# A change to a kernel

A Trainium2 kernel in raw Bass. Each change is traced through the code before it is run; then its result is given, and at the end why.

## The inputs

From the reference program:

~~~python
D_MODEL = 1024
BATCH = 1
SEQ = 512
DEPTH = 1
DEC_BATCH = 8
DEC_SEQ = 4
PAST_LEN = 4096
PAGE_SIZE = 128
SC_DIM = D_MODEL
SC_CONV_W = 3
SSD_EXPAND = 2
SSD_INNER = SSD_EXPAND * D_MODEL
SSD_HEADDIM = 64
SSD_HEADS = SSD_INNER // SSD_HEADDIM
SSD_GROUPS = 4
SSD_STATE = 128
SSD_CONV_W = 4
SSD_CONV_DIM = SSD_INNER + 2 * SSD_GROUPS * SSD_STATE
SSD_CHUNK = 128
MEM_LEN = 256
MEM_HEADS = 4
MEM_HEAD_DIM = D_MODEL // MEM_HEADS
MEM_DIM = MEM_HEADS * MEM_HEAD_DIM
N_BRANCHES = 3
IN_SIZES = (SC_DIM, SC_DIM, SC_DIM, SSD_INNER, SSD_CONV_DIM, SSD_HEADS, MEM_DIM, N_BRANCHES * D_MODEL)
IN_PROJ_DIM = 3 * SC_DIM + SSD_INNER + SSD_CONV_DIM + SSD_HEADS + MEM_DIM + N_BRANCHES * D_MODEL
N_EXP_GROUPS = 4
EXP_PER_GROUP = 8
N_EXPERTS = N_EXP_GROUPS * EXP_PER_GROUP
EXP_TOPK = 2
EXP_FF = 512
MOE_BLOCK = 128
ALPHA = (2 * DEPTH) ** 0.25
BETA = (8 * DEPTH) ** -0.25
LN_EPS = 1e-5
RMS_EPS = 1e-6
kernel_name = "hybrid_sconv_ssd_memxattn_hiermoe_deepnorm_step"
~~~

## The kernel

This version passes the check below. Parts that the changes do not touch are left out, as marked.

~~~python
from contextlib import ExitStack, contextmanager
import concourse.bass as bass
from concourse import mybir
F32 = mybir.dt.float32
F32R = mybir.dt.float32r
I32 = mybir.dt.int32
U32 = mybir.dt.uint32
ALU = mybir.AluOpType
ACT = mybir.ActivationFunctionType
AX = mybir.AxisListType
ds = bass.ds
P = 128
D = 1024
KT = D // P
SEQ, NSEQ, LS = 512, 8, 4
SAMP = NSEQ * LS
T = SEQ + SAMP
HT = T // 2
TT = -(-T // P)
TPAD = TT * P
INNER, HEADS, HD, GROUPS, NS = 2048, 32, 64, 4, 128
HG = HEADS // GROUPS
GT = HG * HD // P
XT = INNER // P
CT = XT + 2 * GROUPS
CHUNKS = SEQ // P
MEM, MH, MHD = 256, 4, 256
NG, EPG, NE, FF = 4, 8, 32, 512
ALPHA = 2.0 ** 0.25
LN_EPS, RMS_EPS = 1e-5, 1e-6
SLAB = 1024
RING = 4
TMP = 576
UP3, UP4 = SEQ + 2 + NSEQ * (LS + 2), SEQ + 3 + NSEQ * (LS + 3)
N_X, N_S, N_Z, N_B, N_A, N_KV, N_M, N_O = 24, 32, 16, 24, 16, 16, 16, 8
DENSE = N_X + N_S + N_Z + N_B + N_A + N_KV + N_M + N_O
STEPS = GROUPS * CHUNKS
# ... lines 38 to 41 left out
ESLAB = 12
ERAW, ESPL = 12, 4
NB = NE + 1
OV0 = DENSE + NB * ESLAB
# ... lines 46 to 53 stand in the diff
    def done(self, ins):
        ins.then_inc(self.sem, 1)
        self.n += 1
        return ins
    def sync(self):
        self.eng.wait_ge(self.sem, self.n + self.shift)
    @contextmanager
    def loop(self, times, steps):
        start = self.n
        with self.eng.Fori(0, times) as i:
            self.shift = i * steps
            yield i
        assert self.n - start == steps, (self.n - start, steps)
        self.shift, self.n = 0, start + times * steps
def build(nc, A):
    with ExitStack() as ctx:
        at = [nc.sbuf_base + 31 & ~31]
        def place(name, shape, dt=F32, base=None):
            size = 4
            for s in shape[1:]:
                size *= s
            size = size + 31 & ~31
            where = at[0] if base is None else base
            if base is None:
                at[0] += size
            assert where + size <= nc.sbuf_usable_end, (name, where + size - nc.sbuf_usable_end)
            return nc.alloc_sbuf_tensor_at(name, shape, dt, offset=where)
# ... lines 81 to 84 left out
        def sem(name):
            return ctx.enter_context(nc.semaphore(name))
        ps = ctx.enter_context(nc.psum_tensor("ps", [P, 8, 512], F32))
        cst = place("cst", [P, CW])
# ... lines 89 to 91 left out
        acs_tok = place("acs_tok", [P, TT, HEADS])
        dte_tok = place("dte_tok", [P, TT, HEADS])
        dec = place("dec", [P, CHUNKS, HEADS])
        decs = place("decs", [P, NSEQ, HEADS])
        small = place("small", [P, 48])
# ... lines 97 to 99 left out
        normw = place("normw", [P, XT])
# ... lines 101 to 104 left out
        xh = place("xh", [P, KT, T], F32R, r_x)
        xl = place("xl", [P, KT, T], F32R, r_x + KT * T * 4)
        tmp_at = at[0]
        tmp = place("tmp", [P, RING, TMP])
# ... lines 109 to 111 left out
        r_m = region(KT * T * 4)
        merged = place("merged", [P, KT, T], F32, r_m)
        hT = place("hT", [P, 2, HG * HD], F32, r_m)
        bc = place("bc", [P, 2, HG, P], F32, r_m + 8192)
        r_v = at[0]
# ... lines 117 to 125 stand in the diff
        cvnew = place("cvnew", [P, CT, NSEQ + 1, 3], F32, t0 + 2304)
        xraw = place("xraw", [P, KT, TPAD], F32, r_m)
        wdt = place("wdt", [P, KT, HEADS], F32, t0 + 4896)
# ... lines 129 to 132 left out
        s0 = t0
        Ef = place("Ef", [P, 2, GT, P], F32, s0)
        xdt = place("xdt", [P, HG * HD], F32, s0 + 4096)
        xdtd = place("xdtd", [P, HG * HD], F32, s0 + 6144)
        btok = place("btok", [P, NS], F32, s0 + 8192)
# ... lines 138 to 163 stand in the diff
        mv = place("mv", [P, 2, D], F32, r_t)
        mmh = place("mmh", [P, KT, MEM], F32R, r_t + 8192)
        mml = place("mml", [P, KT, MEM], F32R, r_t + 16384)
# ... lines 167 to 223 left out
        x_in = [sem(f"x_in{i}") for i in range(4)]
        raw_in = [sem(f"raw_in{i}") for i in range(RING)]
        w_hi = sem("w_hi")
        w_lo = sem("w_lo")
        w_free = sem("w_free")
        evac = sem("evac")
        tmp_free = sem("tmp_free")
        dve_c, pool_c = sem("dve_c"), sem("pool_c")
        x_hi, x_lo = sem("x_hi"), sem("x_lo")
        dt_mm, dt_v, dt_a, acs_st = sem("dt_mm"), sem("dt_v"), sem("dt_a"), sem("acs_st")
        pads, silu_done = sem("pads"), sem("silu_done")
        bc_in, ef_in = [sem(f"bc_in{i}") for i in range(2)], [sem(f"ef_in{i}") for i in range(2)]
        pe_a, pe_b, seg, mexp, mready, xdtd_ready, grp_done = (
# ... lines 237 to 248 stand in the diff
                 "g_in0 g_in1 sc_out0 sc_out1 cur cur_ov fin_in0 fin_in1 gate_v gd_a f_mm f_v f_a f_sd f_p f_st ov_p on").split()
        Z = {n_: sem("z_" + n_) for n_ in names}
        eraw_in = [sem(f"eraw_in{i}") for i in range(ERAW)]
        S0, U0, n, u = {}, {}, 0, 0
        for name, slabs, units in (("X", N_X, 24), ("S", N_S, 32), ("Z", N_Z, 16), ("B", N_B, 16), ("A", N_A, 16),
                                   ("KV", N_KV, 0), ("M", N_M, 16), ("O", N_O, 0)):
            S0[name], U0[name] = n, u
            n, u = n + slabs, u + units
# ... lines 257 to 262 stand in the diff
            return 16 * (b // RING + 1) if i is None else i * (16 * k // RING) + 16 * (b // RING + 1)
        def prompt_sample(flat, pad):
            w = LS + pad
# ... lines 266 to 270 left out
        def _(sp_):
            def load(b, i=None, k=0):
                sp_.wait_ge(w_lo, ix(b + 1, i, k))
                src = A["slabs"][b] if i is None else A["slabs"][ds(ix(b, i, k), 1)].rearrange("o p n -> p (o n)")
                sp_.dma_start(raw[:, b % RING], src).then_inc(raw_in[b % RING], 16)
# ... lines 276 to 290 left out
            sp_.dma_start(cst[:], A["cst"]).then_inc(in_sem["cst"], 16)
            sp_.dma_start(wsc[:], A["wsc"]).then_inc(in_sem["conv"], 16)
            sp_.dma_start(sprev[:], A["sprev"]).then_inc(in_sem["conv"], 16)
            sp_.dma_start(normw[:], A["normw"]).then_inc(in_sem["norm"], 16)
# ... lines 295 to 312 left out
            def load_ef(it):
                g, c = divmod(it, CHUNKS)
                e = g * (CHUNKS - 1) + c - 1
                cols = A["acs"][HG * g:HG * g + HG, c * P:c * P + P].rearrange("(t two) l -> two t l", two=2)
                for half in range(2):
                    sp_.dma_start(Ef[HD * half:HD * half + HD, e % 2], cols[half].partition_broadcast(HD)).then_inc(ef_in[e % 2], 16)
            def spill(j):
# ... lines 320 to 328 left out
            for it in range(STEPS):
                b = S0["S"] + 2 * it
                if it + 2 < STEPS:
                    sp_.wait_ge(mexp, it + 1)
# ... lines 333 to 339 left out
                if it + 2 < STEPS and (it + 2) % CHUNKS:
                    sp_.wait_ge(grp_done, it + 1)
                    load_ef(it + 2)
                load(b + RING + 1)
# ... lines 344 to 372 stand in the diff
            sp_.dma_start(al[:].bitcast(F32), A["ald"].rearrange("k p t -> p k t")).then_inc(Z["a_in"], 16)
            sp_.dma_start(memraw[:], A["memT"]).then_inc(Z["mem_in"], 16)
            stream(S0["A"] + RING, N_A + N_KV, 4)
            sp_.wait_ge(Z["kv_a"], 1)
            sp_.dma_start(A["mk"].rearrange("(m p) d -> p m d", p=P), mk[:]).then_inc(stored, 16)
            sp_.wait_ge(Z["kv_a"], 2)
# ... lines 379 to 384 left out
            sp_.wait_ge(w_free, RING + S0["O"])
# ... lines 386 to 435 left out
            def rows(ap, t):
# ... lines 437 to 451 left out
        def _(pe):
            pe.sem_inc(w_free, RING)
            def slab_unit(b, ub, sh, sl, i=None, k=0, ku=0, first=True, last=True, koff=0):
                pe.wait_ge(w_lo, ix(b + RING + 1, i, k))
                if first:
                    pe.wait_ge(evac, ix(ub + 1, i, ku))
                s = b % RING
                for kk in range(KT):
                    col = slice(kk * P, kk * P + P)
                    for m, (w, x) in enumerate(((wh, sh), (wh, sl), (wl, sh))):
                        for half in range(2):
                            r = nc.tensor.matmul(ps[:, 2 * (ub % 2) + half, 0:HT], w[:, s, col],
                                                 x[:, koff + kk, half * HT:half * HT + HT],
                                                 start=first and kk == 0 and m == 0,
                                                 stop=last and kk == KT - 1 and m == 2)
                r.then_inc(w_free, 1)
# ... lines 468 to 488 left out
            pe.wait_ge(in_sem["cst"], 16)
# ... lines 490 to 513 left out
            for it in range(STEPS):
                g, c = divmod(it, CHUNKS)
                b, u, at_ = S0["S"] + 2 * it, U0["S"] + 2 * it, slice(c * P, c * P + P)
# ... lines 517 to 529 left out
                pe.wait_ge(mready, it + 1)
                pe.wait_ge(btok_ready, it + 1)
                for h in range(HG):
                    nc.tensor.matmul(ps[HD * (h % 2):HD * (h % 2) + HD, 6, (h // 2) * P:(h // 2) * P + P],
                                     xdt[:, h * HD:h * HD + HD], Mt[:, it % 2, h], start=True, stop=True)
# ... lines 535 to 588 stand in the diff
                        pe.wait_ge(Z["a_in"], 32)
                    src = (ah, al) if m >= 2 else (xh, xl)
                    slab_unit(S0["A"] + m, U0["A"] + m, *src, i, 4, 4)
            pe.wait_ge(evac, 2 + U0["M"])
            pe.wait_ge(Z["mem_lo"], 1)
            for what in range(2):
                if what:
                    pe.wait_ge(Z["kv_a"], 1)
# ... lines 597 to 817 left out
        def _(act):
            act.sem_inc(evac, 2)
            def split(b, i=None, k=0):
                act.wait_ge(raw_in[b % RING], fills(b, i, k))
                act.wait_ge(w_free, ix(b + 1, i, k))
                nc.scalar.activation(wh[:, b % RING], raw[:, b % RING], ACT.Copy).then_inc(w_hi, 1)
            def pair(ub):
                return ps[:, 2 * (ub % 2):2 * (ub % 2) + 2, 0:HT]
            def take(b, ub, i=None, k=0, ku=0):
                act.wait_ge(w_free, ix(b + RING + 1, i, k))
                act.wait_ge(tmp_free, ix(ub + 1, i, ku))
            def evacuate(b, ub, func, i=None, k=0, ku=0):
                take(b, ub, i, k, ku)
                nc.scalar.activation(tmp[:, ub % RING, 0:T].rearrange("p (h t) -> p h t", h=2), pair(ub), func).then_inc(evac, 1)
# ... lines 832 to 839 left out
            def conv_in(m, dst, first, i=None):
# ... lines 841 to 848 left out
                row = cv[:, m % 2]
# ... lines 850 to 875 left out
            def decays(it):
# ... lines 877 to 884 left out
                for h in range(HG):
                    r = nc.scalar.activation(Mt[:, it % 2, h], bc[:, it % 2, h], ACT.Relu, scale=-1.0,
                                             bias=acs_tok[:, c, g * HG + h:g * HG + h + 1])
# ... lines 888 to 912 left out
            for it in range(STEPS):
                b, k, r = S0["S"] + 2 * it, it // 4, 2 * (it % 4)
                act.wait_ge(pe_a, it + 1)
                nc.scalar.activation(btok[:], ps[:, 6, 0:P], ACT.Copy).then_inc(btok_ready, 1)
# ... lines 917 to 925 left out
                evacuate_s(r + 1, k)
                if it % 4 == 1:
# ... lines 928 to 965 stand in the diff
                split(b + 2)
                if m == 7:
                    act.wait_ge(Z["mem_in"], 16)
                    nc.scalar.activation(mmh[:], memraw[:], ACT.Copy).then_inc(Z["mem_hi"], 1)
            for what in range(2):
                for kk in range(KT):
                    split(S0["KV"] + KT * what + kk + 2)
                act.wait_ge(w_free, RING + S0["KV"] + KT * (what + 1))
                if what:
                    act.wait_ge(Z["mem_lo"], 1)
                for m in range(2):
                    r = nc.scalar.activation((mk, mv)[what][:, m].rearrange("p (h n) -> p h n", h=2), ps[:, 2 * m:2 * m + 2, :], ACT.Copy)
                r.then_inc(Z["kv_a"], 1)
# ... lines 979 to 982 left out
            def softmax(it):
# ... lines 984 to 986 left out
                nc.scalar.activation(prob[:, it % 2], ps[:, 4 + it % 2, 0:MEM], ACT.Exp, bias=stat[:, 1, it:it + 1],
                                     scale=MHD ** -0.5, accum_out=stat[:, 2, it:it + 1]).then_inc(Z["sm_exp"], 1)
# ... lines 989 to 1096 left out
            last = DENSE + KT + ESLAB * (NE - 1)
# ... lines 1098 to 1126 left out
        def _(pool):
            pool.wait_ge(in_sem["conv"], 64)
            with pool.Fori(0, CT // 4) as i:
                for m in range(4):
# ... lines 1131 to 1134 left out
                    pool.wait_ge(tmp_free, ix(m + 1, i, 4))
                    nc.gpsimd.tensor_copy(seqs[:, :, 0:3], cvprev[:, tile].rearrange("p o b l -> p (o b) l"))
                    nc.gpsimd.memset(slot[:, 0:3], 0.0).then_inc(pads, 1)
                    pool.wait_ge(evac, ix(m + 3, i, 4))
# ... lines 1139 to 1173 stand in the diff
            p_.sync()
            pool.dma_start(A["vtab"].rearrange("(b s) o -> b (s o)", s=P), vinit[:]).then_inc(Z["tab_st"], 16)
            pool.wait_ge(w_free, RING + DENSE)
# ... lines 1177 to 1197 left out
                pool.sem_inc(Z["on"], 1)
# ... lines 1199 to 1207 left out
                pool.sem_inc(Z["on"], 1)
# ... lines 1209 to 1232 left out
                    pool.sem_inc(Z["on"], 1)
# ... lines 1234 to 1240 left out
                    pool.sem_inc(Z["on"], 1)
# ... lines 1242 to 1250 left out
        def _(dve):
# ... lines 1252 to 1256 left out
            def low(b, i=None, k=0):
                dve.wait_ge(w_hi, ix(b + 1, i, k))
                s = b % RING
                v.tensor_tensor(wl[:, s], raw[:, s], wh[:, s].bitcast(F32), ALU.subtract).then_inc(w_lo, 1)
# ... lines 1261 to 1273 left out
                dve.wait_ge(in_sem["cst"], 16)
# ... lines 1275 to 1338 left out
            def conv_a(j):
# ... lines 1340 to 1345 left out
                row, w_ = vrow[:, 0:n_], lambda k: wsc[:, j, k:k + 1]
# ... lines 1347 to 1359 left out
            def product_a(j):
                ub = triple(j)[2]
                t_, w = tmp[:, ub % RING], LS + 2
# ... lines 1363 to 1373 left out
            for it in range(STEPS):
                g, c = divmod(it, CHUNKS)
                s, b, k, at_ = it % 2, S0["S"] + 2 * it, it // 4, slice(c * P, c * P + P)
                of8 = lambda t_: t_[:, c, g * HG:g * HG + HG].unsqueeze(2).to_broadcast([P, HG, HD])
# ... lines 1378 to 1392 left out
                tiles, h3 = xs[:, g * GT:g * GT + GT, at_], as8(hT[:, g % 2])
                intra = ps[:, 6, :].rearrange("p (j t) -> p j t", j=GT)
                if c:
# ... lines 1396 to 1404 left out
                    v.tensor_tensor(h3, h3, as8(ps[:, 4, :]), ALU.add).then_inc(grp_done, 1)
                else:
# ... lines 1407 to 1411 left out
                    v.tensor_copy(h3, as8(ps[:, 4, :])).then_inc(grp_done, 1)
                low(b + 3)
                if it % 4 == 1:
                    product_a(2 * k)
                if it % 4 == 2:
                    conv_a(2 * k + 1)
# ... lines 1418 to 1496 stand in the diff
                if m % 4 >= 2:
                    dve.wait_ge(evac, u + 3)
                    g_, y_ = tmp[:, m % 4 - 2, 0:T], tmp[:, m % 4, 0:T]
# ... lines 1500 to 1503 left out
                if m % 4 == 3:
                    c_.sync()
                    dve.sem_inc(tmp_free, 4)
                if m == 8:
                    dve.wait_ge(Z["mem_hi"], 1)
                    v.tensor_tensor(mml[:], memraw[:], mmh[:].bitcast(F32), ALU.subtract).then_inc(Z["mem_lo"], 1)
# ... lines 1510 to 1512 left out
            v.tensor_copy(mkT[:].rearrange("p (a f) m -> p a (f m)", a=4), ps[:, 4:8, :]).then_inc(Z["mkT_v"], 1)
# ... lines 1514 to 1564 left out
            for t in range(TT):
                n = min(P, T - t * P)
                row = x1[0:n, t, 0:512]
# ... lines 1568 to 1687 left out
            def h_low(n_, i=None, k=0):
                dve.wait_ge(Z["hT_hi"], ix(n_ + 1, i, k))
                v.tensor_tensor(hTl[:].rearrange("p k q -> p (k q)"), ps[:, 4, :], hTh[:].rearrange("p k q -> p (k q)").bitcast(F32),
                                ALU.subtract).then_inc(Z["hT_lo"], 1)
            def y_out(n_, s, bend, i=None, k=0, kb=0, fill=None):
                dve.wait_ge(w_free, ix(RING + bend + 1, i, kb))
                if fill is not None or n_ >= 2:
                    dve.wait_ge(Z[f"sc_out{s}"], fill if fill is not None else ix(16 * (n_ // 2), i, 16))
                v.tensor_copy(yb[:, s, 512:1024], ps[:, 6, :]).then_inc(Z["y_ev1"], 1)
            for b in range(3):
# ... lines 1698 to 1704 stand in the diff
                elow(DENSE + b)
            hidden(0)
# ... lines 1707 to 1724 left out
            last = DENSE + KT + ESLAB * (NE - 1)
# ... lines 1726 to 1769 left out
def kernel(**inputs):
# ... lines 1771 to 1773 left out
    I = {k: np.asarray(v)[0] if np.asarray(v).ndim and k not in ("x_prompt", "x_sample", "mem_prompt") else np.asarray(v)
# ... lines 1775 to 1778 left out
    def cols(w):
        return w.reshape(w.shape[0] // P, P, *w.shape[1:]).transpose(1, 0, *range(2, w.ndim + 1))
    w = I["w_in"]
    o_b, o_c, o_x, o_z = 0, D, 2 * D, 3 * D
# ... lines 1783 to 1785 left out
    o_g = o_q + D
    def pick(a, m):
        return tiles(w[:, a:a + m])
    def mix(*lists):
        return [t for group in zip(*lists) for t in group]
    b_in = [tiles(I["w_ssd_out"][h * D:(h + 1) * D]) for h in range(2)]
# ... lines 1792 to 1794 left out
    scanned, gated = [], []
    for k in range(0, KT, 2):
# ... lines 1797 to 1803 stand in the diff
    x = np.concatenate([I["x_prompt"].reshape(SEQ, D), I["x_sample"].reshape(SAMP, D), np.zeros((TPAD - T, D), np.float32)])
    conv = lambda a: np.concatenate([a[..., INNER:], a[..., :INNER]], -1)
    tri = np.triu(np.ones((P, P), np.float32))
    same = np.kron(np.eye(NSEQ, dtype=np.float32), np.ones((LS, LS), np.float32))
    cst = np.zeros((P, CW), np.float32)
    cst[:, C_ID:C_ID + P] = np.eye(P)
    cst[:, C_TRI:C_TRI + P] = tri
# ... lines 1811 to 1816 stand in the diff
    cst[:, C_IOTA:C_IOTA + NE] = NE - np.arange(NE)
    cst[:, C_E128:C_E128 + NE] = P * np.arange(NE)
# ... lines 1819 to 1840 left out
    A, arrays = {}, {}
    for name, a in ins.items():
        arrays["in_" + name] = np.ascontiguousarray(a)
        A[name] = nc.dram_tensor("in_" + name, a.shape, mybir.dt.from_np(a.dtype), kind="ExternalInput").ap()
    for name, shape in SHAPES.items():
        A[name] = nc.dram_tensor("out_" + name, shape, F32, kind="ExternalOutput").ap()
    A["acs"] = nc.dram_tensor("acs_dram", (HEADS, T), F32).ap()
# ... lines 1848 to 1865 left out
~~~

## The check

Each version is built for the chip and then run in the instruction-level simulator with its race detector on. The run must end, and the outputs must be finite and agree with the reference within bounds. A version can fail by a data race, a semaphore race, a deadlock, NaN or inf, wrong values, a read of memory that it has not written, or a refusal by the build. The simulator fills memory that was never written with NaN and refuses most reads of bytes that still belong to an earlier tile.

## Change 1, to the kernel above

~~~diff
--- before.py
+++ after.py
@@ -46,8 +46,8 @@
 SKIP = 1 << 20
 C_ID, C_TRI, C_STRI, C_SUF, C_ONE = 0, 128, 256, 384, 512
 C_STRIS, C_SUFS, C_BM, C_IOTA, C_E128, C_TOK, C_G = 640, 672, 704, 712, 744, 776, 786
-C_OB, C_VAL = 790, 798
-CW = 800
+C_OB, C_VAL, C_MEAN = 790, 798, 800
+CW = 928
 class Count:
     def __init__(self, eng, sem):
         self.eng, self.sem, self.n, self.shift = eng, sem, 0, 0
@@ -117,9 +117,9 @@
         at[0] += KT * T * 4
         r_hi = region(XT * T * 4)
         xs = place("xs", [P, XT, T], F32, r_hi)
-        yh = place("yh", [P, XT, T], F32R, r_hi)
+        yl = place("yl", [P, XT, T], F32R, r_hi)
         r_t = at[0]
-        yl = place("yl", [P, XT, T], F32R, r_t)
+        yh = place("yh", [P, XT, T], F32R, r_t)
         BC = place("BC", [P, 2 * GROUPS, T], F32, r_t)
         t0 = r_t + 2 * GROUPS * T * 4
         cvprev = place("cvprev", [P, CT, NSEQ, 3], F32, t0)
@@ -138,26 +138,24 @@
         cbm = place("cbm", [P, P], F32, s0 + 8704)
         Mt = place("Mt", [P, 2, HG, P], F32, s0 + 9216)
         yt = place("yt", [P, GT, P], F32, s0 + 17408)
-        stg_s = place("stg_s", [P, GT + 1, SAMP], F32, s0)
-        M_s = place("M_s", [SAMP, HG, SAMP], F32, s0 + 1280)
-        bc_s = place("bc_s", [SAMP, HEADS, SAMP], F32, s0 + 3328)
-        xdt_s = place("xdt_s", [SAMP, HG * HD], F32, s0 + 7424)
-        E_s = place("E_s", [P, XT, SAMP], F32, s0 + 9472)
-        cbm_s = place("cbm_s", [SAMP, SAMP], F32, s0 + 11520)
-        xdtd_s = place("xdtd_s", [SAMP, GROUPS, HG * HD], F32, s0 + 11776)
-        btok_s = place("btok_s", [SAMP, GROUPS * NS], F32, s0 + 19968)
-        btok_m = place("btok_m", [SAMP, 2, GROUPS * NS], F32, s0)
-        ysb = place("ysb", [P, XT, SAMP], F32, s0 + 4096)
-        scr = place("scr", [P, XT, SAMP], F32, s0 + 7424)
+        ssum = place("ssum", [P, GROUPS, T], F32, r_t)
+        xdtd_s = place("xdtd_s", [SAMP, GROUPS, HG * HD], F32, r_t + 4 * GROUPS * T)
+        M_s = place("M_s", [SAMP, HEADS, SAMP], F32, s0)
+        E_s = place("E_s", [P, XT, SAMP], F32, s0 + 4096)
+        xdt_s = place("xdt_s", [SAMP, HG * HD], F32, s0 + 6144)
+        btok_s = place("btok_s", [SAMP, GROUPS * NS], F32, s0 + 8192)
+        btok_m = place("btok_m", [SAMP, 2, GROUPS * NS], F32, s0 + 10240)
+        cbm_s = place("cbm_s", [SAMP, SAMP], F32, s0 + 14336)
+        BCs = place("BCs", [P, 2 * GROUPS, SAMP], F32, s0 + 14464)
+        zs = place("zs", [P, XT, SAMP], F32, s0 + 15488)
+        ysb = place("ysb", [P, XT, SAMP], F32, s0 + 17536)
         hs = [place(f"hs{i}", [P, HEADS * HD], F32, r_m + 8192 * i) for i in range(2)]
         at[0] = s0 + 20480
         up = place("up", [P, UP3])
+        scr = place("scr", [P, XT, SAMP], F32, s0 + 20480)
         vrow = place("vrow", [P, UP3], F32, r_m + 4096)
         cv = place("cv", [P, 2, TMP], F32, r_v + 3072)
-        sq = place("sq", [P, GT, T], F32, r_m)
-        yn = place("yn", [P, 2, T], F32, r_m + 4 * GT * T)
-        ssum = place("ssum", [P, T], F32, r_m + 4 * (GT + 2) * T)
-        rst = place("rst", [P, T], F32, r_m + 4 * (GT + 3) * T)
+        rst = place("rst", [P, GROUPS, T], F32, tmp_at)
         ah = place("ah", [P, KT, T], F32R, r_hi)
         al = place("al", [P, KT, T], F32R, r_hi + 4 * KT * T)
         memraw = place("memraw", [P, KT, MEM], F32, r_t)
@@ -237,12 +235,12 @@
             sem("pe_a"), sem("pe_b"), sem("seg"), sem("mexp"), sem("mready"), sem("xdtd_ready"), sem("grp_done"))
         btok_ready = sem("btok_ready")
         stored = sem("stored")
-        sm_in, sa, sb_, sst_in, sst_pe, sst_mul, sst_add, sst_out = (
-            sem("sm_in"), sem("sa"), sem("sb_"), [sem("sst_in0"), sem("sst_in1")], sem("sst_pe"), sem("sst_mul"),
+        sm_in, sa, sb_, sst_in, sst_pe, sst_add, sst_out = (
+            sem("sm_in"), sem("sa"), sem("sb_"), [sem("sst_in0"), sem("sst_in1")], sem("sst_pe"),
             sem("sst_add"), [sem("sst_out0"), sem("sst_out1")])
         dt_v1, sst_y, sm_btok = sem("dt_v1"), sem("sst_y"), sem("sm_btok")
-        s_stg, s_grp, s_e = sem("s_stg"), sem("s_grp"), sem("s_e")
-        names = ("sq_done ss_done rms_mm rms_a yn_ready yh_done yl_done prod ah_done al_done spill a_in mem_in mem_hi mem_lo kv_a mkT_mm mkT_v "
+        s_free, s_bc = sem("s_free"), sem("s_bc")
+        names = ("z_prod sq_done ss_done rms_mm rst_done yn_ready yh_done yl_done prod ah_done al_done spill a_in mem_in mem_hi mem_lo kv_a mkT_mm mkT_v "
                  "kv_st kvb_in0 kvb_in1 sc_mm sm_neg sm_exp sm_p pt_mm pt_a o_mm o_hi o_lo s_sT kvb_used "
                  "mg_t mg_a mg_v xt_in ln_in o_bank o_tile xpre ln_sd ln_mul ln_add x1_st tr_mm tr_a lg_mm r1_v r1_a r2_v rank_mm nov_v "
                  "nov_mm slot_v tab_st scat vload gi_v xT_mm xg_hi xg_lo sil h_v hT_mm hT_hi hT_lo y_ev0 y_ev1 "
@@ -257,6 +255,7 @@
         ident = cst[:, C_ID:C_ID + P]
         tri = cst[:, C_TRI:C_TRI + P]
         ones = cst[:, C_ONE:C_ONE + P]
+        mean = cst[:, C_MEAN:C_MEAN + P]
         def ix(b, i=None, k=0):
             return b if i is None else i * k + b
         def fills(b, i=None, k=0):
@@ -344,29 +343,33 @@
             spill(KT - 1)
             store_h(GROUPS - 1)
             cols = A["acs"][:, SEQ:T]
-            sp_.dma_start(bc_s[:], cols.partition_broadcast(SAMP)).then_inc(sm_in, 16)
+            sp_.dma_start(M_s[:], cols.partition_broadcast(SAMP)).then_inc(sm_in, 16)
             for half in range(2):
                 sp_.dma_start(E_s[HD * half:HD * half + HD],
                               cols.rearrange("(t two) l -> two t l", two=2)[half].partition_broadcast(HD)
                               ).then_inc(sm_in, 16)
             sp_.dma_start(A["snew"], snew[:]).then_inc(stored, 16)
             sp_.wait_ge(stored, 96)
-            for b in range(NSEQ):
+            def load_h(b):
                 if b >= 2:
                     sp_.wait_ge(sst_out[b % 2], 16 * (b // 2))
                 sp_.dma_start(hs[b % 2][:], A["h0"][b]).then_inc(sst_in[b % 2], 16)
-                if b >= 1:
-                    sp_.wait_ge(sst_add, b)
-                    sp_.dma_start(A["h_sample"][b - 1], hs[(b - 1) % 2][:]).then_inc(sst_out[(b - 1) % 2], 16)
-            sp_.wait_ge(sst_add, NSEQ)
-            sp_.dma_start(A["h_sample"][NSEQ - 1], hs[(NSEQ - 1) % 2][:]).then_inc(sst_out[(NSEQ - 1) % 2], 16)
-            for b in range(2):
-                sp_.wait_ge(sst_out[b], 16 * NSEQ // 2)
+            def store_hs(b):
+                sp_.wait_ge(sst_add, GROUPS * (b + 1))
+                sp_.dma_start(A["h_sample"][b], hs[b % 2][:]).then_inc(sst_out[b % 2], 16)
+            load_h(0)
+            load_h(1)
+            for z in range(N_Z):
+                load(S0["Z"] + RING + z)
+                if 6 <= z < 6 + NSEQ:
+                    store_hs(z - 6)
+                if 7 <= z < 5 + NSEQ:
+                    load_h(z - 5)
             def stream(first, count, k):
                 with sp_.Fori(0, count // k) as i:
                     for m in range(k):
                         load(first + m, i, k)
-            stream(S0["Z"] + RING, N_Z + N_B, 4)
+            stream(S0["B"] + RING, N_B, 4)
             sp_.wait_ge(Z["spill"], 32 * KT)
             sp_.wait_ge(w_free, RING + S0["A"])
             sp_.dma_start(ah[:].bitcast(F32), A["ahd"].rearrange("k p t -> p k t")).then_inc(Z["a_in"], 16)
@@ -535,54 +538,72 @@
                 pe.wait_ge(xdtd_ready, it + 1)
                 nc.tensor.matmul(ps[:, 4, :], btok[:], xdtd[:], start=True, stop=True).then_inc(pe_b, 1)
                 slab_unit(b + 1, u + 1, xh, xl)
-            for g in range(GROUPS):
-                pe.wait_ge(s_stg, g + 1)
-                if g == 0:
-                    pe.wait_ge(grp_done, STEPS)
-                else:
-                    pe.wait_ge(mready, CHUNKS * GROUPS + g)
-                    pe.wait_ge(btok_ready, CHUNKS * GROUPS + g)
+            def sample_in(g):
+                if g:
+                    pe.wait_ge(s_free, g)
                 for j in range(GT):
-                    nc.tensor.transpose(ps[0:SAMP, 4, j * P:j * P + P], stg_s[:, j], ident)
-                nc.tensor.transpose(ps[0:SAMP, 5, 0:P], stg_s[:, GT], ident)
-                nc.tensor.matmul(ps[0:SAMP, 5, P:P + SAMP], stg_s[:, GT], BC[:, GROUPS + g, SEQ:T], start=True, stop=True
-                                 ).then_inc(sa, 1)
-                pe.wait_ge(mready, CHUNKS * GROUPS + g + 1)
+                    nc.tensor.transpose(ps[0:SAMP, 4, j * P:j * P + P], xs[:, g * GT + j, SEQ:T], ident)
+                nc.tensor.transpose(ps[0:SAMP, 5, 0:P], BCs[:, g], ident)
+                nc.tensor.matmul(ps[0:SAMP, 5, P:P + SAMP], BCs[:, g], BCs[:, GROUPS + g], start=True, stop=True).then_inc(sa, 1)
+            def sample_out(g):
+                pe.wait_ge(mready, STEPS + g + 1)
                 for h in range(HG):
                     col = (g * GT + h // 2) * SAMP
                     r = nc.tensor.matmul(ps[HD * (h % 2):HD * (h % 2) + HD, 6, col:col + SAMP],
-                                         xdt_s[:, h * HD:h * HD + HD], M_s[:, h], start=True, stop=True)
+                                         xdt_s[:, h * HD:h * HD + HD], M_s[:, g * HG + h], start=True, stop=True)
                 r.then_inc(sb_, 1)
-            pe.wait_ge(xdtd_ready, CHUNKS * GROUPS + GROUPS)
-            pe.wait_ge(evac, 2 + U0["Z"])
-            for b in range(NSEQ):
+            def state_y(b):
                 pe.wait_ge(sst_in[b % 2], 16 * (b // 2 + 1))
                 for j in range(XT):
                     r = nc.tensor.matmul(ps[:, 7, j * SAMP + LS * b:j * SAMP + LS * b + LS], hs[b % 2][:, j * P:j * P + P],
-                                     BC[:, GROUPS + j // GT, SEQ + LS * b:SEQ + LS * b + LS], start=True, stop=True)
+                                         BCs[:, GROUPS + j // GT, LS * b:LS * b + LS], start=True, stop=True)
                 r.then_inc(sst_y, 1)
+            def state_add(b, g):
+                n_ = GROUPS * b + g
                 pe.wait_ge(sm_btok, b + 1)
-                if b:
-                    pe.wait_ge(sst_add, b)
-                for g in range(GROUPS):
-                    r = nc.tensor.matmul(ps[:, g, :], btok_m[:, b % 2, g * NS:g * NS + NS], xdtd_s[:, g], start=True, stop=True)
-                r.then_inc(sst_pe, 1)
-            pe.wait_ge(sst_add, NSEQ)
-            with pe.Fori(0, N_Z // 4) as i:
-                for m in range(4):
-                    slab_unit(S0["Z"] + m, U0["Z"] + m, xh, xl, i, 4, 4)
-                pe.wait_ge(Z["ss_done"], ix(2, i, 1))
-                for half in range(2):
-                    r = nc.tensor.matmul(ps[:, 4 + half, 0:HT], ones, ssum[:, half * HT:half * HT + HT], start=True, stop=True)
-                r.then_inc(Z["rms_mm"], 1)
-            with pe.Fori(0, 2) as i:
-                for m in range(4):
-                    b, u = S0["B"] + 3 * m, U0["B"] + 2 * m
-                    slab_unit(b, u, xh, xl, i, 12, 8)
-                    if m == 0:
-                        pe.wait_ge(Z["yl_done"], XT)
-                    slab_unit(b + 1, u + 1, yh, yl, i, 12, 8, last=False)
-                    slab_unit(b + 2, u + 1, yh, yl, i, 12, 8, first=False, koff=KT)
+                if n_ >= 2:
+                    pe.wait_ge(sst_add, n_ - 1)
+                nc.tensor.matmul(ps[:, 4 + g % 2, :], btok_m[:, b % 2, g * NS:g * NS + NS], xdtd_s[:, g], start=True, stop=True
+                                 ).then_inc(sst_pe, 1)
+            def z_unit(z):
+                slab_unit(S0["Z"] + z, U0["Z"] + z, xh, xl)
+            z_unit(0)
+            pe.wait_ge(grp_done, STEPS)
+            pe.wait_ge(s_bc, 1)
+            sample_in(0)
+            for g in range(GROUPS):
+                z_unit(g + 1)
+                sample_out(g)
+                if g + 1 < GROUPS:
+                    sample_in(g + 1)
+            pe.wait_ge(xdtd_ready, STEPS + GROUPS)
+            for b in range(NSEQ):
+                state_y(b)
+                state_add(b, 0)
+                state_add(b, 1)
+                z_unit(GROUPS + 1 + b)
+                state_add(b, 2)
+                state_add(b, 3)
+            for z in range(GROUPS + 1 + NSEQ, N_Z):
+                z_unit(z)
+            def mean_square(g):
+                nc.tensor.matmul(ps[:, 4 + g, :], mean, ssum[:, g, 0:SEQ], start=True, stop=True).then_inc(Z["rms_mm"], 1)
+            for j in range(KT):
+                slab_unit(S0["B"] + j, U0["B"] + j, xh, xl)
+                if j == 0:
+                    pe.wait_ge(Z["ss_done"], 1)
+                    pe.wait_ge(tmp_free, RING + U0["Z"] + N_Z)
+                    nc.tensor.matmul(ps[:, 7, 0:GROUPS * SAMP], mean, ssum[:, :, SEQ:T], start=True, stop=True).then_inc(Z["rms_mm"], 1)
+                    for g in range(3):
+                        mean_square(g)
+                if j == 1:
+                    pe.wait_ge(Z["rst_done"], 1)
+                    mean_square(3)
+            pe.wait_ge(Z["yl_done"], XT)
+            for j in range(KT):
+                b, u = S0["B"] + KT + 2 * j, U0["B"] + KT + j
+                slab_unit(b, u, yh, yl, last=False)
+                slab_unit(b + 1, u, yh, yl, first=False, koff=KT)
             with pe.Fori(0, N_A // 4) as i:
                 for m in range(4):
                     if m == 2:
@@ -928,38 +949,40 @@
                     high_a(2 * k)
             act.wait_ge(Z["spill"], 32 * KT)
             act.wait_ge(sm_in, 48)
-            nc.scalar.activation(E_s[:], E_s[:], ACT.Exp).then_inc(s_e, 1)
-            for g in range(GROUPS):
-                act.wait_ge(seg, STEPS + g + 1)
-                nc.scalar.activation(M_s[:], M_s[:], ACT.Exp).then_inc(mexp, 1)
-            act.wait_ge(s_grp, 1)
+            nc.scalar.activation(E_s[:], E_s[:], ACT.Exp)
+            act.wait_ge(seg, STEPS + 1)
+            nc.scalar.activation(M_s[:], M_s[:], ACT.Exp).then_inc(mexp, 1)
+            act.wait_ge(s_bc, 1)
+            def square(z):
+                act.wait_ge(Z["z_prod"], z + 1)
+                out = tmp[:, z % RING, 0:SEQ] if z % GT else ssum[:, z // GT, 0:SEQ]
+                nc.scalar.activation(out, xs[:, z, 0:SEQ], ACT.Square).then_inc(Z["sq_done"], 1)
+            for z in range(N_Z):
+                b, u = S0["Z"] + z, U0["Z"] + z
+                take(b, u)
+                nc.scalar.activation(zs[:, z], pair(u)[:, 1, HT - SAMP:HT], ACT.Silu)
+                nc.scalar.activation(tmp[:, z % RING, 0:T].rearrange("p (h t) -> p h t", h=2), pair(u), ACT.Silu).then_inc(evac, 1)
+                split(b + 2)
+                if z:
+                    square(z - 1)
+            def high_y(j):
+                act.wait_ge(Z["yn_ready"], j + 1)
+                nc.scalar.activation(yh[:, j], xs[:, j], ACT.Copy).then_inc(Z["yh_done"], 1)
+            square(N_Z - 1)
             for b in range(2):
                 act.wait_ge(sst_out[b], 16 * NSEQ // 2)
-            with act.Fori(0, N_Z // 4) as i:
-                act.wait_ge(Z["ss_done"], ix(1, i, 1))
-                for m in range(4):
-                    b, u = S0["Z"] + m, U0["Z"] + m
-                    evacuate(b, u, ACT.Silu, i, 4, 4)
-                    split(b + 2, i, 4)
-                    act.wait_ge(tmp_free, ix(u + RING + 1, i, 4))
-                    nc.scalar.activation(sq[:, m], xs[:, ds(ix(m, i, 4), 1)].rearrange("p o t -> p (o t)"), ACT.Square
-                                         ).then_inc(Z["sq_done"], 1)
-                act.wait_ge(Z["rms_mm"], ix(1, i, 1))
-                nc.scalar.activation(rst[:].rearrange("p (h t) -> p h t", h=2), ps[:, 4:6, 0:HT], ACT.Sqrt,
-                                     bias=small[:, 40:41], scale=1.0 / (GT * P)).then_inc(Z["rms_a"], 1)
-                for j in range(GT):
-                    act.wait_ge(Z["yn_ready"], ix(j + 1, i, 4))
-                    act.sem_inc(Z["on"], 1)
-                    nc.scalar.activation(yh[:, ds(ix(j, i, 4), 1)].rearrange("p o t -> p (o t)"), yn[:, j % 2], ACT.Copy
-                                         ).then_inc(Z["yh_done"], 1)
-            with act.Fori(0, 2) as i:
-                for m in range(4):
-                    b, u = S0["B"] + 3 * m, U0["B"] + 2 * m
-                    evacuate(b, u, ACT.Sigmoid, i, 12, 8)
-                    split(b + 2, i, 12)
-                    split(b + 3, i, 12)
-                    evacuate(b + 2, u + 1, ACT.Copy, i, 12, 8)
-                    split(b + 4, i, 12)
+            for j in range(KT):
+                b, u = S0["B"] + j, U0["B"] + j
+                act.wait_ge(w_free, b + RING + 1)
+                nc.scalar.activation(merged[:, j].rearrange("p (h t) -> p h t", h=2), pair(u), ACT.Sigmoid).then_inc(evac, 1)
+                split(b + 2)
+                for t in range(XT * (j - 1) // (KT - 1) if j else 0, XT * j // (KT - 1)):
+                    high_y(t)
+            for j in range(KT):
+                b, u = S0["B"] + KT + 2 * j, U0["B"] + KT + j
+                split(b + 2)
+                evacuate(b + 1, u, ACT.Copy)
+                split(b + 3)
             for m in range(N_A):
                 b, u = S0["A"] + m, U0["A"] + m
                 evacuate(b, u, ACT.Copy if m % 4 >= 2 else ACT.Sigmoid)
@@ -1139,35 +1162,7 @@
                     new = cvnew[:, tile].rearrange("p o b l -> p (o b) l")
                     nc.gpsimd.tensor_copy(new[:, 0], slot[:, SEQ:SEQ + 3])
                     nc.gpsimd.tensor_copy(new[:, 1:NSEQ + 1], seqs[:, :, LS:w]).then_inc(pads, 1)
-            pool.wait_ge(grp_done, STEPS)
-            for g in range(GROUPS):
-                if g:
-                    pool.wait_ge(sa, g)
-                nc.gpsimd.tensor_copy(stg_s[:, 0:GT], xs[:, g * GT:g * GT + GT, SEQ:T])
-                nc.gpsimd.tensor_copy(stg_s[:, GT], BC[:, g, SEQ:T]).then_inc(s_stg, 1)
-            pool.wait_ge(btok_ready, CHUNKS * GROUPS + GROUPS)
-            pool.wait_ge(sb_, GROUPS)
-            pool.wait_ge(mready, CHUNKS * GROUPS + GROUPS)
-            for b in range(NSEQ):
-                if b >= 2:
-                    pool.wait_ge(sst_pe, b - 1)
-                nc.gpsimd.tensor_scalar(btok_m[:, b % 2], btok_s[:], cst[0:SAMP, C_BM + b:C_BM + b + 1], 1.0, ALU.mult, ALU.mult
-                                        ).then_inc(sm_btok, 1)
-                pool.wait_ge(sst_y, b + 1)
-                h3 = hs[b % 2][:].rearrange("p (h d) -> p h d", h=HEADS)
-                nc.gpsimd.tensor_tensor(h3, h3, decs[:, b].unsqueeze(2).to_broadcast([P, HEADS, HD]), ALU.mult).then_inc(sst_mul, 1)
             p_ = Count(pool, pool_c)
-            pool.sem_inc(Z["ss_done"], 1)
-            with p_.loop(N_Z // 4, 2) as i:
-                pool.wait_ge(Z["sq_done"], ix(2, i, 4))
-                p_.done(nc.gpsimd.tensor_tensor(ssum[:], sq[:, 0], sq[:, 1], ALU.add))
-                for m in (2, 3):
-                    pool.wait_ge(Z["sq_done"], ix(m + 1, i, 4))
-                    p_.sync()
-                    r = nc.gpsimd.tensor_tensor(ssum[:], ssum[:], sq[:, m], ALU.add)
-                    if m == 2:
-                        p_.done(r)
-                r.then_inc(Z["ss_done"], 1)
             pool.wait_ge(w_free, RING + S0["O"])
             p_.done(nc.gpsimd.memset(vinit[:], SKIP))
             p_.done(nc.gpsimd.memset(vidx[:, NBLK:NBLK + 1], SKIP))
@@ -1418,79 +1413,122 @@
                 if it % 4 == 3:
                     low_a(2 * k + 1)
                     dve.sem_inc(tmp_free, 2)
+            c_.done(v.memset(small[:, 41:42], LN_EPS))
             dve.wait_ge(grp_done, STEPS)
+            v.tensor_copy(BCs[:], BC[:, :, SEQ:T]).then_inc(s_bc, 1)
             dve.wait_ge(sm_in, 48)
-            for g in range(GROUPS):
+            c_.done(v.tensor_tensor(M_s[:], M_s[:], acs_tok[0:SAMP, CHUNKS].unsqueeze(2).to_broadcast([SAMP, HEADS, SAMP]), ALU.subtract))
+            c_.sync()
+            v.tensor_scalar(M_s[:], M_s[:], 0.0, None, ALU.min).then_inc(seg, 1)
+            def z_product(z):
+                dve.wait_ge(evac, 2 + U0["Z"] + z + 1)
+                v.tensor_tensor(xs[:, z, 0:SEQ], xs[:, z, 0:SEQ], tmp[:, z % RING, 0:SEQ], ALU.mult).then_inc(Z["z_prod"], 1)
+            def z_sum(z):
+                dve.wait_ge(Z["sq_done"], z + 1)
+                if z % GT:
+                    row = ssum[:, z // GT, 0:SEQ]
+                    if z % GT > 1:
+                        dve.wait_ge(tmp_free, RING + U0["Z"] + z)
+                    v.tensor_tensor(row, row, tmp[:, z % RING, 0:SEQ], ALU.add).then_inc(tmp_free, 1)
+                else:
+                    dve.sem_inc(tmp_free, 1)
+            def mask(b):
+                if b >= 2:
+                    dve.wait_ge(sst_pe, GROUPS * (b - 1))
+                v.tensor_scalar(btok_m[:, b % 2], btok_s[:], cst[0:SAMP, C_BM + b:C_BM + b + 1], None, ALU.mult).then_inc(sm_btok, 1)
+            def sample(g):
+                of8 = lambda t_: t_[0:SAMP, CHUNKS, g * HG:g * HG + HG].unsqueeze(2).to_broadcast([SAMP, HG, HD])
                 dve.wait_ge(sa, g + 1)
                 if g:
                     dve.wait_ge(sb_, g)
-                as8 = lambda ap: ap.rearrange("p (h d) -> p h d", h=HG)
-                of8 = lambda t_: t_[0:SAMP, CHUNKS, g * HG:g * HG + HG].unsqueeze(2).to_broadcast([SAMP, HG, HD])
                 c_.done(v.tensor_tensor(as8(xdt_s[:]), as8(ps[0:SAMP, 4, :]), of8(dt_tok), ALU.mult))
-                v.tensor_copy(btok_s[:, g * NS:g * NS + NS], ps[0:SAMP, 5, 0:P]).then_inc(btok_ready, 1)
+                c_.done(v.tensor_copy(btok_s[:, g * NS:g * NS + NS], ps[0:SAMP, 5, 0:P]))
                 c_.done(v.tensor_tensor(cbm_s[:], ps[0:SAMP, 5, P:P + SAMP], cst[0:SAMP, C_STRIS:C_STRIS + SAMP], ALU.mult))
-                for h in range(HG):
-                    r = v.tensor_scalar(M_s[:, h], bc_s[:, g * HG + h], acs_tok[0:SAMP, CHUNKS, g * HG + h:g * HG + h + 1], 0.0,
-                                        ALU.subtract, ALU.min)
-                r.then_inc(seg, 1)
-                c_.sync()
+                c_.sync()
+                dve.sem_inc(s_free, 1)
+                dve.wait_ge(mexp, STEPS + 1)
+                rows = M_s[:, g * HG:g * HG + HG]
+                v.tensor_tensor(rows, rows, cbm_s[:].unsqueeze(1).to_broadcast([SAMP, HG, SAMP]), ALU.mult).then_inc(mready, 1)
                 v.tensor_tensor(as8(xdtd_s[:, g]), as8(xdt_s[:]), of8(dte_tok), ALU.mult).then_inc(xdtd_ready, 1)
-                dve.wait_ge(mexp, CHUNKS * GROUPS + g + 1)
-                v.tensor_tensor(M_s[:], M_s[:], cbm_s[:].unsqueeze(1).to_broadcast([SAMP, HG, SAMP]), ALU.mult).then_inc(mready, 1)
+            def add_state(b, g):
+                dve.wait_ge(sst_pe, GROUPS * b + g + 1)
+                part = hs[b % 2][:, g * HG * HD:(g + 1) * HG * HD]
+                v.tensor_tensor(part, part, ps[:, 4 + g % 2, :], ALU.add).then_inc(sst_add, 1)
+            low(S0["Z"] + 2)
+            for g in range(GROUPS):
+                sample(g)
+                low(S0["Z"] + g + 3)
+                z_product(g)
+                if g:
+                    z_sum(g - 1)
+            mask(0)
             for b in range(NSEQ):
-                dve.wait_ge(sst_pe, b + 1)
-                dve.wait_ge(sst_mul, b + 1)
-                v.tensor_tensor(hs[b % 2][:].rearrange("p (g n) -> p g n", g=GROUPS), hs[b % 2][:].rearrange("p (g n) -> p g n", g=GROUPS),
-                                ps[:, 0:GROUPS, :], ALU.add).then_inc(sst_add, 1)
+                z = GROUPS + 1 + b
+                h3 = hs[b % 2][:].rearrange("p (h d) -> p h d", h=HEADS)
+                dve.wait_ge(sst_y, b + 1)
+                c_.done(v.tensor_tensor(h3, h3, decs[:, b].unsqueeze(2).to_broadcast([P, HEADS, HD]), ALU.mult))
+                c_.sync()
+                add_state(b, 0)
+                add_state(b, 1)
+                low(S0["Z"] + z + 2)
+                z_product(z - 1)
+                z_sum(z - 2)
+                if b + 1 < NSEQ:
+                    mask(b + 1)
+                add_state(b, 2)
+                add_state(b, 3)
             as16 = lambda ap: ap.rearrange("p (j t) -> p j t", j=XT)
             xsmp = xs[:, :, SEQ:T]
-            dve.wait_ge(s_e, 1)
             dve.wait_ge(sb_, GROUPS)
             c_.done(v.tensor_tensor(ysb[:], as16(ps[:, 7, :]), E_s[:], ALU.mult))
             c_.done(v.tensor_tensor(scr[:], xsmp, dskip[:].unsqueeze(2).to_broadcast([P, XT, SAMP]), ALU.mult))
             c_.sync()
             c_.done(v.tensor_tensor(ysb[:], ysb[:], scr[:], ALU.add))
             c_.sync()
-            v.tensor_tensor(xsmp, ysb[:], as16(ps[:, 6, :]), ALU.add).then_inc(s_grp, 1)
-            c_.done(v.memset(small[:, 40:41], RMS_EPS))
-            c_.done(v.memset(small[:, 41:42], LN_EPS))
-            dve.wait_ge(s_grp, 1)
+            c_.done(v.tensor_tensor(ysb[:], ysb[:], as16(ps[:, 6, :]), ALU.add))
+            for z in range(GROUPS + 1 + NSEQ, N_Z):
+                low(S0["Z"] + z + 2)
+                z_product(z - 1)
+                z_sum(z - 2)
+            low(S0["B"] + 2)
+            z_product(N_Z - 1)
             c_.sync()
-            with c_.loop(N_Z // 4, 1) as i:
-                for m in range(4):
-                    b, u = S0["Z"] + m, U0["Z"] + m
-                    tile = xs[:, ds(ix(m, i, 4), 1)].rearrange("p o t -> p (o t)")
-                    dve.wait_ge(evac, ix(u + 3, i, 4))
-                    v.tensor_tensor(tile, tile, tmp[:, m % RING, 0:T], ALU.mult).then_inc(tmp_free, 1)
-                    low(b + 2, i, 4)
-                dve.wait_ge(Z["rms_a"], ix(1, i, 1))
-                dve.wait_ge(tmp_free, ix(U0["Z"] + 4 + RING, i, 4))
-                c_.done(v.reciprocal(rst[:], rst[:]))
-                c_.sync()
-                def norm_low(j):
-                    dve.wait_ge(Z["yh_done"], ix(j + 1, i, 4))
-                    tile = yh[:, ds(ix(j, i, 4), 1)].rearrange("p o t -> p (o t)").bitcast(F32)
-                    v.tensor_tensor(yl[:, ds(ix(j, i, 4), 1)].rearrange("p o t -> p (o t)"), yn[:, j % 2], tile, ALU.subtract
-                                    ).then_inc(Z["yl_done"], 1)
-                for j in range(GT):
-                    at_ = ds(ix(j, i, 4), 1)
-                    if j >= 2:
-                        dve.wait_ge(Z["yl_done"], ix(j - 1, i, 4))
-                    v.scalar_tensor_tensor(yn[:, j % 2], xs[:, at_].rearrange("p o t -> p (o t)"), normw[:, at_], rst[:],
-                                           ALU.mult, ALU.mult).then_inc(Z["yn_ready"], 1)
-                    if j:
-                        norm_low(j - 1)
-                norm_low(GT - 1)
-                dve.wait_ge(Z["yl_done"], ix(GT, i, 4))
-            with c_.loop(2, 0) as i:
-                for m in range(4):
-                    b, u = S0["B"] + 3 * m, U0["B"] + 2 * m
-                    low(b + 2, i, 12)
-                    low(b + 3, i, 12)
-                    dve.wait_ge(evac, ix(u + 4, i, 8))
-                    v.tensor_tensor(merged[:, ds(ix(m, i, 4), 1)].rearrange("p o t -> p (o t)"), tmp[:, 2 * m % RING, 0:T],
-                                    tmp[:, (2 * m + 1) % RING, 0:T], ALU.mult).then_inc(tmp_free, 2)
-                    low(b + 4, i, 12)
+            c_.done(v.tensor_tensor(xsmp, ysb[:], zs[:], ALU.mult))
+            c_.sync()
+            c_.done(v.tensor_tensor(scr[:], xsmp, xsmp, ALU.mult))
+            c_.sync()
+            v.tensor_reduce(ssum[:, :, SEQ:T], scr[:].rearrange("p (g j) t -> p g t j", g=GROUPS), AX.X, ALU.add).then_inc(Z["ss_done"], 1)
+            z_sum(N_Z - 2)
+            z_sum(N_Z - 1)
+            dve.wait_ge(Z["rms_mm"], 1)
+            v.tensor_scalar(rst[:, :, SEQ:T], ps[:, 7, 0:GROUPS * SAMP].rearrange("p (g t) -> p g t", g=GROUPS), RMS_EPS, -0.5,
+                            ALU.add, ALU.mult).then_inc(Z["rst_done"], 1)
+            def root(g):
+                dve.wait_ge(Z["rms_mm"], g + 2)
+                v.tensor_scalar(rst[:, g, 0:SEQ], ps[:, 4 + g, :], RMS_EPS, -0.5, ALU.add, ALU.mult).then_inc(Z["rst_done"], 1)
+            for g in range(3):
+                root(g)
+            def low_y(j):
+                dve.wait_ge(Z["yh_done"], j + 1)
+                v.tensor_tensor(yl[:, j], xs[:, j], yh[:, j].bitcast(F32), ALU.subtract).then_inc(Z["yl_done"], 1)
+            for j in range(1, KT):
+                low(S0["B"] + j + 2)
+                for t in range(XT * (j - 1) // (KT - 1), XT * j // (KT - 1)):
+                    if t == 3 * GT:
+                        root(3)
+                    dve.wait_ge(Z["rst_done"], 2 + t // GT)
+                    v.scalar_tensor_tensor(xs[:, t], xs[:, t], normw[:, t:t + 1], rst[:, t // GT], ALU.mult, ALU.mult
+                                           ).then_inc(Z["yn_ready"], 1)
+                    if t:
+                        low_y(t - 1)
+            low_y(XT - 1)
+            dve.sem_inc(tmp_free, KT)
+            for j in range(KT):
+                b, u = S0["B"] + KT + 2 * j, U0["B"] + KT + j
+                low(b + 2)
+                dve.wait_ge(evac, u + 3)
+                v.tensor_tensor(merged[:, j], merged[:, j], tmp[:, u % RING, 0:T], ALU.mult).then_inc(tmp_free, 1)
+                low(b + 3)
             for m in range(N_A):
                 b, u = S0["A"] + m, U0["A"] + m
                 low(b + 2)
@@ -1698,7 +1736,7 @@
                 elow(DENSE + b)
                 if b == 2:
                     dve.wait_ge(Z["vload"], 16)
-                    dve.wait_ge(pool_c, 3 + 4 * 2)
+                    dve.wait_ge(pool_c, 3)
                     v.tensor_scalar(gidx[:], vidx[:], 1, None, ALU.logical_shift_right).then_inc(Z["gi_v"], 1)
             x_low(0, 0)
             for b in range(3, KT + 3):
@@ -1797,7 +1835,7 @@
         scanned += [sc[k], sx[k], sb[k], sc[k + 1], sx[k + 1], sb[k + 1], sq_[k], sq_[k + 1]]
         gated += [ga[k], ga[k + 1], ya[k], ya[k + 1]]
     stream = [*pick(o_xbc + INNER, 2 * GROUPS * NS), *pick(o_xbc, INNER),
-              *scanned, *pick(o_z, INNER), *mix(pick(o_g + D, D), b_in[0], b_in[1]),
+              *scanned, *pick(o_z, INNER), *pick(o_g + D, D), *mix(b_in[0], b_in[1]),
               *gated, *chunks(I["w_mem_k"]), *chunks(I["w_mem_v"]),
               *mix(pick(o_g + 2 * D, D), tiles(I["w_mem_out"])), *wo]
     assert len(stream) == DENSE
@@ -1811,6 +1849,7 @@
     cst[:, C_STRI:C_STRI + P] = np.triu(np.ones((P, P)), 1)
     cst[:, C_SUF:C_SUF + P] = np.tril(np.ones((P, P)), -1)
     cst[:, C_ONE:C_ONE + P] = 1
+    cst[:, C_MEAN:C_MEAN + P] = 1 / (GT * P)
     cst[:SAMP, C_STRIS:C_STRIS + SAMP] = tri[:SAMP, :SAMP] * same
     cst[:SAMP, C_SUFS:C_SUFS + SAMP] = np.tril(np.ones((SAMP, SAMP)), -1) * same
     cst[:SAMP, C_BM:C_BM + NSEQ] = np.kron(np.eye(NSEQ), np.ones((LS, 1)))
~~~

### Trace

1. Hunks in order.
- Constants: `C_MEAN` at 800, `CW = 928`.
- Placement: `yh` and `yl` swap regions. `ssum` and `xdtd_s` move onto `BC`. The sample buffers are re-laid in s0. `scr` lies on `up`, `rst` on `tmp`.
- Semaphores: `sst_mul`, `s_stg`, `s_grp`, `s_e`, `rms_a` go. `s_free`, `s_bc`, `z_prod`, `rst_done` come.
- SP: `M_s`/`E_s` loads, and `load_h`/`store_hs` woven into the Z slab loads.
- PE: Z units (banks 0-3) interleaved with the sample work (banks 4-7), then B, with the mean squares after its first two units.
- ACT: Z loop with `zs` and `square`, B split into a gate pass and a product pass, `high_y`.
- Pool: sample and sum work removed. `pool_c` wait goes from 11 to 3.
- DVE: matching rewrite; `rst` from two `tensor_scalar` forms.
- Host: B slabs reordered, mean columns filled.

2. Overlays in s0. `M_s` takes 32·32·4 = 4096 bytes, `E_s` starts at 4096, `xdt_s` at 6144, `btok_s` at 8192, `btok_m` at 10240..14336, `cbm_s` to 14464, `BCs` to 15488, `zs` to 17536, `ysb` to 19584. None overlap one another. `BCs` covers old `Mt` slot 1, last read by PE before the step-15 matmul into bank 4. DVE passes that matmul before its sixteenth `grp_done`, and the Trainium skill's TensorE page says matmuls complete in program order. ACT writes `zs` and `ssum` only after `act.wait_ge(s_bc, 1)`, so `BC` has been copied. These overlays hold.

3. Sample banks. `sample_in(g)` writes banks 4 and 5 after `s_free` g, which DVE raises after `c_.sync()` over its three readers. `state_add(0, 0)` waits `sm_btok` 1, from `mask(0)`, behind `sample(3)`. For n_ = 2, bank 4 again, the wait is `sst_add` 1, the add of n_ = 0. For n_ = 31, bank 5, it is 30, the add of n_ = 29. Each bank is free when rewritten.

4. SP and state loads. z = 6: `load(Z+10)` needs `low(Z+6)`, issued in `sample` trip g = 3. Then `store_hs(0)` needs `sst_add` 4. DVE's `low(Z+7)` inside b = 0 needs slab Z+7, loaded at z = 3. z = 7: `store_hs(1)`, then `load_h(2)` waits `sst_out[0]` 16. z = 13: `store_hs(7)`. Could a store block a slab DVE needs? Trip b needs slab Z+7+b, loaded at z = 3+b, ahead of `store_hs(b)` at z = 6+b. No cycle here.

5. First Z trips. DVE begins with `low(Z+2)`, which waits `w_hi` Z+3. ACT at z = 0 does `take`, both Silu copies, `split(Z+2)`. ACT at z = 1 does `split(Z+3)` and only then `square(0)`, waiting `z_prod` 1. DVE at g = 0 does `low(Z+3)`, then `z_product(0)`. The split precedes the square on ACT, and the low precedes the product on DVE, so the orders agree. Middle trip z = 8: ACT `split(Z+10)`, then `square(7)`; DVE b = 3: `low(Z+10)`, then `z_product(7)`. They agree again.

6. Last Z trips. DVE's b = 7 has z = 12: `low(Z+14)`, `z_product(11)`. The tail loop runs z = 13, 14, 15: `low(Z+15)`, `z_product(12)`; `low(Z+16)`, `z_product(13)`; `low(Z+17)`, `z_product(14)`. With N_Z = 16, Z+16 is B+0 and Z+17 is B+1. After the loop, `z_prod` stands at 15. The next DVE lines are `low(S0["B"] + 2)` and then `z_product(N_Z - 1)`.

Does ACT split B+2 without needing `z_product(15)`? ACT at z = 15 runs `split(b + 2)`, which is Z+17 = B+1, then `square(14)`, satisfied by `z_prod` 15. After the loop comes `square(N_Z - 1)`, whose first line is `act.wait_ge(Z["z_prod"], z + 1)`, that is 16. The split of B+2 is in the B loop at j = 0, behind that square and the `sst_out` waits.

7. Can anything else release it? `low(B+2)` executes `dve.wait_ge(w_hi, ix(b + 1, i, k))`, so it needs `w_hi` = B+3. Each `split` adds one, for its own slab. The pairing in step 5 (low Z+2 against split Z+2), and the older form where ACT ran `split(b + 2, i, 4)` against `low(b + 2, i, 4)`, show the count carries no surplus. The sixteenth `z_prod` increment exists only in `z_product(15)`, behind the blocked low on the same DVE queue; the skill describes VectorE and ScalarE as strict FIFO.

So DVE waits for ACT's split of B+2, ACT waits for DVE's product 15, and neither moves. PE then stops too: slab B+0's unit can run, but `Z["ss_done"]` follows the blocked DVE lines. The cycle has no timing in it; every schedule reaches it.

8. Remaining places: `rst`. `v.tensor_scalar(rst[:, g, 0:SEQ], ps[:, 4 + g, :], RMS_EPS, -0.5, ALU.add, ALU.mult)` gives -(ms + eps)/2, and the tail form is the same. The removed code took `ACT.Sqrt`, then `v.reciprocal`. Nothing after it takes a root before `scalar_tensor_tensor(xs..., normw..., rst..., ALU.mult, ALU.mult)`. The RMS norm needs (ms + eps) to the power -1/2, so the branch would come out finite and wrong, were it reached.

9. `yh` over `ssum`. `high_y(0)` and `(1)` run at ACT j = 1 after `w_free` shows slab B+1 done, behind mean squares 0 to 2 on PE. `high_y(3)` at j = 2 follows slab B+2, behind `mean_square(3)`. Sound. `mean_square(3)` takes bank 7 after `rst_done` 1, so after the tail read. `root(3)` runs at t = 12, with `rms_mm` 5 reached.

10. `tmp_free`. The Z sums bring it to RING + U0B. `dve.sem_inc(tmp_free, KT)` covers the eight gate units, whose results go straight to `merged`, and comes after `low_y(15)`, so after the last read of `rst`. The B product units' takes line up. `merged` over `hs` waits on both `sst_out` at 64. The Pool's 3 fits the two printed memsets plus one increment in lines left out; that line is not shown.

11. Weighing. Two faults stand. The wait cycle between DVE's `low(S0["B"] + 2)` and ACT's `square(N_Z - 1)` is met at the end of the Z phase, on every schedule. The missing root would give wrong values only in a run that ends, so it ranks second. No race was found ahead of the cycle in the printed lines. The forecast is a deadlock. The rest of the rewrite is full working code, so it does not read as plainly a stub.

Verdict before the run: it deadlocks (chance of passing: 3 in 100).

### Result

The version failed with a data race.

~~~text
RaceCondition: Single-core race (core 0)
WRITE(xdt_s_95) without proper synchronization with prior op READ(xdt_s_95) which is DVE instruction #451, but this WRITE is only synchronized with DVE instructions through #450.
Prior Instruction I-11526 : DVE TensorTensor out=[dt.float32@xdtd_s_92_set:[[2048, 32], [1, 512]]] in=[dt.float32@xdt_s_95_set:[[512, 32], [1, 512]], dt.float32@dte_tok_53_set+128:[[160, 32], [1, 8], [0, 64]]] op=AluOpType.mult  update:S[xdtd_ready]++1
Current Instruction I-11533 : DVE TensorTensor wait:S[sb_]>=1 out=[dt.float32@xdt_s_95_set:[[512, 32], [1, 512]]] in=[dt.float32@ps_set+2048:[[4096, 32], [1, 512]], dt.float32@dt_tok_50_set+136:[[160, 32], [1, 8], [0, 64]]] op=AluOpType.mult  update:S[dve_c]++1
~~~

## Why change 1 failed

Another version passed the same check. Against the failing version (the hunks that bear on the fault; 4 others are left out):

~~~diff
--- before.py
+++ after.py
@@ -968,7 +967,13 @@
             def high_y(j):
                 act.wait_ge(Z["yn_ready"], j + 1)
                 nc.scalar.activation(yh[:, j], xs[:, j], ACT.Copy).then_inc(Z["yh_done"], 1)
+            def log_rms(g, bank):
+                act.wait_ge(Z["rms_mm"], g + 1)
+                nc.scalar.activation(rst[:, g, 0:SEQ], ps[:, bank, :], ACT.Ln, bias=small[:, 40:41]).then_inc(Z["rst_ln"], 1)
             square(N_Z - 1)
+            act.wait_ge(tmp_free, RING + U0["Z"] + N_Z)
+            for g in range(3):
+                log_rms(g, 4 + g)
             for b in range(2):
                 act.wait_ge(sst_out[b], 16 * NSEQ // 2)
             for j in range(KT):
@@ -976,6 +981,13 @@
                 act.wait_ge(w_free, b + RING + 1)
                 nc.scalar.activation(merged[:, j].rearrange("p (h t) -> p h t", h=2), pair(u), ACT.Sigmoid).then_inc(evac, 1)
                 split(b + 2)
+                if j == 0:
+                    log_rms(3, 4)
+                    act.wait_ge(Z["rms_mm"], 5)
+                    nc.scalar.activation(rst[:, :, SEQ:T], ps[:, 7, 0:GROUPS * SAMP].rearrange("p (g t) -> p g t", g=GROUPS), ACT.Ln,
+                                         bias=small[:, 40:41]).then_inc(Z["rst_ln"], 1)
+                    act.wait_ge(Z["rst_ln"], 5)
+                    nc.scalar.activation(rst[:], rst[:], ACT.Exp, scale=-0.5).then_inc(Z["rst_done"], 1)
                 for t in range(XT * (j - 1) // (KT - 1) if j else 0, XT * j // (KT - 1)):
                     high_y(t)
             for j in range(KT):
@@ -1441,6 +1454,7 @@
                 dve.wait_ge(sa, g + 1)
                 if g:
                     dve.wait_ge(sb_, g)
+                    dve.wait_ge(xdtd_ready, STEPS + g)
                 c_.done(v.tensor_tensor(as8(xdt_s[:]), as8(ps[0:SAMP, 4, :]), of8(dt_tok), ALU.mult))
                 c_.done(v.tensor_copy(btok_s[:, g * NS:g * NS + NS], ps[0:SAMP, 5, 0:P]))
                 c_.done(v.tensor_tensor(cbm_s[:], ps[0:SAMP, 5, P:P + SAMP], cst[0:SAMP, C_STRIS:C_STRIS + SAMP], ALU.mult))
@@ -1490,7 +1504,6 @@
                 low(S0["Z"] + z + 2)
                 z_product(z - 1)
                 z_sum(z - 2)
-            low(S0["B"] + 2)
             z_product(N_Z - 1)
             c_.sync()
             c_.done(v.tensor_tensor(xsmp, ysb[:], zs[:], ALU.mult))
@@ -1500,23 +1513,14 @@
             v.tensor_reduce(ssum[:, :, SEQ:T], scr[:].rearrange("p (g j) t -> p g t j", g=GROUPS), AX.X, ALU.add).then_inc(Z["ss_done"], 1)
             z_sum(N_Z - 2)
             z_sum(N_Z - 1)
-            dve.wait_ge(Z["rms_mm"], 1)
-            v.tensor_scalar(rst[:, :, SEQ:T], ps[:, 7, 0:GROUPS * SAMP].rearrange("p (g t) -> p g t", g=GROUPS), RMS_EPS, -0.5,
-                            ALU.add, ALU.mult).then_inc(Z["rst_done"], 1)
-            def root(g):
-                dve.wait_ge(Z["rms_mm"], g + 2)
-                v.tensor_scalar(rst[:, g, 0:SEQ], ps[:, 4 + g, :], RMS_EPS, -0.5, ALU.add, ALU.mult).then_inc(Z["rst_done"], 1)
-            for g in range(3):
-                root(g)
+            low(S0["B"] + 2)
             def low_y(j):
                 dve.wait_ge(Z["yh_done"], j + 1)
                 v.tensor_tensor(yl[:, j], xs[:, j], yh[:, j].bitcast(F32), ALU.subtract).then_inc(Z["yl_done"], 1)
             for j in range(1, KT):
                 low(S0["B"] + j + 2)
+                dve.wait_ge(Z["rst_done"], 1)
                 for t in range(XT * (j - 1) // (KT - 1), XT * j // (KT - 1)):
-                    if t == 3 * GT:
-                        root(3)
-                    dve.wait_ge(Z["rst_done"], 2 + t // GT)
                     v.scalar_tensor_tensor(xs[:, t], xs[:, t], normw[:, t:t + 1], rst[:, t // GT], ALU.mult, ALU.mult
                                            ).then_inc(Z["yn_ready"], 1)
                     if t:
~~~

The message names two DVE instructions. One is `sample(g)`'s last operation, which reads `xdt_s` into `xdtd_s[:, g]` and raises `xdtd_ready` (I-11526, #451). The other is the next trip's write of `xdt_s` (I-11533).

That write waits for `sa` g+1 and `sb_` g. `sb_` follows PE's `pe.wait_ge(mready, STEPS + g + 1)`, and `mready` is raised by the `M_s` multiply issued just before the read. So `sb_` proves DVE finished through #450, one instruction short. `c_.sync()` also stands before both, and `low`, `z_product` and the sums wait on nothing the read raises.

The kernel before the change issued the `xdtd_s` operation first and the `mready` multiply after it, so `sb_` covered both. The change swapped them.

The repair adds `dve.wait_ge(xdtd_ready, STEPS + g)`, which orders the pair properly.

The deciding rule, from the message: between two VectorE compute instructions, a rewrite needs a wait or an explicit drain covering the earlier read, although both are on one engine. On a chip harm is unlikely (not run): VectorE is strict FIFO and, although the skill says that a next op which is not held starts before the pipe empties, the ops of `low` and `z_product` lie between. Its measured same-engine hazard is a read after a write, not this.

The trace in hindsight. Step 11 said "No race was found ahead of the cycle", but no step followed `xdt_s` from one `sample` trip to the next. Step 2 checked only its bytes, and step 3 only the bank readers behind `s_free`. That `sb_` frees everything in the trip went untested. The printed diff showed the swap: `mready` now precedes the `xdtd_ready` operation, while the rewrite waits only on `sa` and `sb_`, neither of which follows `xdtd_ready`.

Steps 6 and 7 describe a real cycle (not run to): `low(S0["B"] + 2)` stood before `z_product(N_Z - 1)`, while ACT's split of B+2 stood behind `square(N_Z - 1)`. It is met later, at the end of Z, whereas the race comes between sample trips. The passing version moves that `low` after the product and sums, so it lacks the cycle. Step 8's missing root also holds in the code; the passing version computes it with `ACT.Ln`, then `ACT.Exp` at `scale=-0.5`.

To carry over. When a rewrite swaps two operations of a looped body, take each buffer the next trip overwrites and check that some wait covers the increment of its last reader, on the same engine too. A semaphore raised one instruction earlier does not.
